# Ordering of the Vector engine's PSUM reads in the rotary-embedding and q/k-norm loop

A Trainium2 kernel in raw Bass, reviewed for correctness before it was run.

## The reference

~~~python
import math
import jax, jax.numpy as jnp
from jax import lax
import numpy as np
D_MODEL = 2048
BATCH = 1
SEQ = 256
DEPTH = 1
N_HEADS = 8
HEAD_DIM = 128
ATTN_W = N_HEADS * HEAD_DIM
MOBA_BLOCK = 256
MOBA_TOPK = 3
Q_CHUNK = 64
POOL_WINDOWS = (2, 4, 8, 16)
POOL_GROUPS = len(POOL_WINDOWS)
POOL_W = 1024
POOL_GW = POOL_W // POOL_GROUPS
IN_W = 3 * ATTN_W + POOL_W
N_BRANCH = 2
D_FF = 5632
CONV_W = 3
ROPE_THETA = 10000.0
EPS = 1e-6
NEG = -1e30
kernel_name = "hybrid_moba_pool_convffn_block"
def rmsnorm(x, g):
    x32 = x.astype(jnp.float32)
    y = x32 * lax.rsqrt(jnp.mean(x32 * x32, axis=-1, keepdims=True) + EPS)
    return (y * g.astype(jnp.float32)).astype(x.dtype)
def modulate(h, shift, scale):
    return h * (1 + scale[:, None, :]) + shift[:, None, :]
def rope(t, pos):
    half = t.shape[-1] // 2
    inv = ROPE_THETA ** (-jnp.arange(half, dtype=jnp.float32) / half)
    ang = pos.astype(jnp.float32)[:, None] * inv[None, :]
    cos, sin = jnp.cos(ang), jnp.sin(ang)
    t32 = t.astype(jnp.float32)
    t1, t2 = t32[..., :half], t32[..., half:]
    return jnp.concatenate([t1 * cos - t2 * sin, t2 * cos + t1 * sin], axis=-1).astype(t.dtype)
def moba_attention(q, k, v):
    B, H, S, hd = q.shape
    nb = -(-S // MOBA_BLOCK)
    pad = nb * MOBA_BLOCK - S
    k_blk = jnp.pad(k, ((0, 0), (0, 0), (0, pad), (0, 0))).reshape(B, H, nb, MOBA_BLOCK, hd)
    v_blk = jnp.pad(v, ((0, 0), (0, 0), (0, pad), (0, 0))).reshape(B, H, nb, MOBA_BLOCK, hd)
    k_mean = jnp.mean(k_blk.astype(jnp.float32), axis=3)
    topk = min(MOBA_TOPK, nb)
    n_chunks = S // Q_CHUNK
    scale = hd ** -0.5
    b_idx = jnp.arange(B)[:, None, None, None]
    h_idx = jnp.arange(H)[None, :, None, None]
    blk_ids = jnp.arange(nb)
    def one_chunk(ci):
        q0 = ci * Q_CHUNK
        own = q0 // MOBA_BLOCK
        qc = lax.dynamic_slice_in_dim(q, q0, Q_CHUNK, axis=2).astype(jnp.float32) * scale
        qpos = q0 + jnp.arange(Q_CHUNK)
        gate = jnp.einsum('bhqd,bhnd->bhqn', qc, k_mean)
        gate = jnp.where(blk_ids[None, None, None, :] < own, gate, NEG)
        _, sel = lax.top_k(gate, topk)
        valid = sel < own
        k_sel = k_blk[b_idx, h_idx, sel].astype(jnp.float32)
        v_sel = v_blk[b_idx, h_idx, sel].astype(jnp.float32)
        s_sel = jnp.einsum('bhqd,bhqjkd->bhqjk', qc, k_sel)
        s_sel = jnp.where(valid[..., None], s_sel, NEG).reshape(B, H, Q_CHUNK, topk * MOBA_BLOCK)
        k_own = lax.dynamic_index_in_dim(k_blk, own, axis=2, keepdims=False).astype(jnp.float32)
        v_own = lax.dynamic_index_in_dim(v_blk, own, axis=2, keepdims=False).astype(jnp.float32)
        s_own = jnp.einsum('bhqd,bhkd->bhqk', qc, k_own)
        kpos = own * MOBA_BLOCK + jnp.arange(MOBA_BLOCK)
        s_own = jnp.where(kpos[None, :] <= qpos[:, None], s_own, NEG)
        p = jax.nn.softmax(jnp.concatenate([s_sel, s_own], axis=-1), axis=-1)
        p_sel = p[..., :topk * MOBA_BLOCK].reshape(B, H, Q_CHUNK, topk, MOBA_BLOCK)
        p_own = p[..., topk * MOBA_BLOCK:]
        o = (jnp.einsum('bhqjk,bhqjkd->bhqd', p_sel, v_sel)
             + jnp.einsum('bhqk,bhkd->bhqd', p_own, v_own))
        return o.astype(q.dtype)
    out = lax.map(one_chunk, jnp.arange(n_chunks))
    return out.transpose(1, 2, 0, 3, 4).reshape(B, H, S, hd)
def multiscale_pool(u, w_grp, ls):
    B, S, C = u.shape
    u32 = u.astype(jnp.float32)
    cs0 = jnp.concatenate([jnp.zeros((B, 1, C), jnp.float32), jnp.cumsum(u32, axis=1)], axis=1)
    t = jnp.arange(S)
    pooled = []
    for g, w in enumerate(POOL_WINDOWS):
        sl = cs0[..., g * POOL_GW:(g + 1) * POOL_GW]
        lag = jnp.concatenate([jnp.zeros((B, w - 1, POOL_GW), jnp.float32), sl[:, :S - w + 1]], axis=1)
        cnt = jnp.minimum(t + 1, w).astype(jnp.float32)[None, :, None]
        pooled.append((sl[:, 1:] - lag) / cnt)
    d = (jnp.concatenate(pooled, axis=-1) - u32).astype(u.dtype).reshape(B, S, POOL_GROUPS, POOL_GW)
    mixed = jnp.einsum('bsgc,gcd->bsgd', d, w_grp).reshape(B, S, C)
    return mixed * ls
def hybrid_mixer(h, pos, w_in, q_norm_g, k_norm_g, w_pool_grp, pool_scale,
                 w_attn_br, w_pool_br, w_gate, b_gate, w_o):
    B, S, _ = h.shape
    proj = h @ w_in
    q = proj[..., :ATTN_W]
    k = proj[..., ATTN_W:2 * ATTN_W]
    v = proj[..., 2 * ATTN_W:3 * ATTN_W]
    u = proj[..., 3 * ATTN_W:]
    to_heads = lambda t: t.reshape(B, S, N_HEADS, HEAD_DIM).transpose(0, 2, 1, 3)
    q = rope(rmsnorm(to_heads(q), q_norm_g), pos)
    k = rope(rmsnorm(to_heads(k), k_norm_g), pos)
    v = to_heads(v)
    attn = moba_attention(q, k, v).transpose(0, 2, 1, 3).reshape(B, S, ATTN_W)
    y_attn = attn @ w_attn_br
    y_pool = multiscale_pool(u, w_pool_grp, pool_scale) @ w_pool_br
    gates = jax.nn.sigmoid(h @ w_gate + b_gate)
    merged = gates[..., :D_MODEL] * y_attn + gates[..., D_MODEL:] * y_pool
    return merged @ w_o
def conv_glu_ffn(h, w_up, conv_w, conv_b, w_down):
    S = h.shape[1]
    up = h @ w_up
    up_pad = jnp.pad(up, ((0, 0), (CONV_W - 1, 0), (0, 0)))
    conv = conv_b + sum(conv_w[j] * up_pad[:, j:j + S] for j in range(CONV_W))
    a, b = conv[..., :D_FF], conv[..., D_FF:]
    return (jax.nn.silu(a) * b) @ w_down
def setup_inputs(seed: int = 0) -> dict:
    key = jax.random.key(seed)
    ks = jax.random.split(key, 20)
    nrm = lambda k, shape, s: jax.random.normal(k, shape, jnp.float32) * s
    L = DEPTH
    return {
        "x": nrm(ks[0], (BATCH, SEQ, D_MODEL), 1.0),
        "c": nrm(ks[1], (BATCH, D_MODEL), 1.0),
        "w_ada": nrm(ks[2], (L, D_MODEL, 6 * D_MODEL), 0.1 * D_MODEL ** -0.5),
        "b_ada": nrm(ks[3], (L, 6 * D_MODEL), 0.02),
        "norm_mix_g": 1.0 + nrm(ks[4], (L, D_MODEL), 0.02),
        "w_in": nrm(ks[5], (L, D_MODEL, IN_W), D_MODEL ** -0.5),
        "q_norm_g": 1.0 + nrm(ks[6], (L, HEAD_DIM), 0.02),
        "k_norm_g": 1.0 + nrm(ks[7], (L, HEAD_DIM), 0.02),
        "w_pool_grp": nrm(ks[8], (L, POOL_GROUPS, POOL_GW, POOL_GW), POOL_GW ** -0.5),
        "pool_scale": 1.0 + nrm(ks[9], (L, POOL_W), 0.02),
        "w_attn_br": nrm(ks[10], (L, ATTN_W, D_MODEL), ATTN_W ** -0.5),
        "w_pool_br": nrm(ks[11], (L, POOL_W, D_MODEL), POOL_W ** -0.5),
        "w_gate": nrm(ks[12], (L, D_MODEL, N_BRANCH * D_MODEL), D_MODEL ** -0.5),
        "b_gate": nrm(ks[13], (L, N_BRANCH * D_MODEL), 0.02),
        "w_o": nrm(ks[14], (L, D_MODEL, D_MODEL), D_MODEL ** -0.5),
        "norm_ffn_g": 1.0 + nrm(ks[15], (L, D_MODEL), 0.02),
        "w_up": nrm(ks[16], (L, D_MODEL, 2 * D_FF), D_MODEL ** -0.5),
        "conv_w": nrm(ks[17], (L, CONV_W, 2 * D_FF), CONV_W ** -0.5),
        "conv_b": nrm(ks[18], (L, 2 * D_FF), 0.02),
        "w_down": nrm(ks[19], (L, D_FF, D_MODEL), D_FF ** -0.5),
    }
def reference(x, c, w_ada, b_ada, norm_mix_g, w_in, q_norm_g, k_norm_g, w_pool_grp,
              pool_scale, w_attn_br, w_pool_br, w_gate, b_gate, w_o, norm_ffn_g,
              w_up, conv_w, conv_b, w_down):
    S = x.shape[1]
    pos = jnp.arange(S)
    for l in range(DEPTH):
        mod = jax.nn.silu(c) @ w_ada[l] + b_ada[l]
        sh1, sc1, g1, sh2, sc2, g2 = jnp.split(mod, 6, axis=-1)
        h = modulate(rmsnorm(x, norm_mix_g[l]), sh1, sc1)
        x = x + g1[:, None, :] * hybrid_mixer(
            h, pos, w_in[l], q_norm_g[l], k_norm_g[l], w_pool_grp[l], pool_scale[l],
            w_attn_br[l], w_pool_br[l], w_gate[l], b_gate[l], w_o[l])
        h = modulate(rmsnorm(x, norm_ffn_g[l]), sh2, sc2)
        x = x + g2[:, None, :] * conv_glu_ffn(h, w_up[l], conv_w[l], conv_b[l], w_down[l])
    return x
_drawn_inputs = setup_inputs
def setup_inputs(seed=0):
    import zlib
    import numpy as np
    out = dict(_drawn_inputs(seed))
    spreads = {}
    factors = {'b_ada': 3.54,
     'norm_mix_g': 8.0,
     'q_norm_g': 8.0,
     'k_norm_g': 8.0,
     'pool_scale': 28.126,
     'w_attn_br': 7.155,
     'w_gate': 4.617,
     'b_gate': 40.801,
     'norm_ffn_g': 24.214,
     'conv_b': 26.253}
    for name, (base, spread) in spreads.items():
        noise = np.random.default_rng([zlib.crc32(name.encode()), seed]).standard_normal(out[name].shape)
        drawn = base * np.exp(spread * noise) if base else spread * noise
        out[name] = __import__('jax').numpy.asarray(drawn.astype(out[name].dtype))
    for name, factor in factors.items():
        out[name] = (out[name] * factor).astype(out[name].dtype)
    return out
~~~

## The kernel before

This version failed with a data race:

~~~text
PsumBankConflict: PSUM bank conflict (core 0): DVE READ(bank0) and the earlier Activation READ(bank0) both use PSUM bank 0, partitions 0-31, and nothing orders them: the earlier instruction is Activation instruction #141 and engine DVE is only synchronized with Activation instructions through #136. Two engines may not access one 2048-byte PSUM bank within the same 32-partition quadrant at the same time, reads included and whether or not their bytes overlap (here partitions 0-127 on Activation and 0-127 on DVE): the bank is one single-ported RAM per partition and the hardware does not arbitrate. On trn2 the NEFF runs to completion and NRT reports TRAINIUM_NC_ERROR_TYPE_PSUM_COLLISION (NRT_EXEC_COMPLETED_WITH_ERR, code 1004), a colliding read can return corrupted data and a colliding Activation or DVE write is mostly dropped; measured for every pairing of a PE write, an Activation read or write and a DVE read or write in one block, clean across quadrants and across banks. Order the two with a semaphore wait, or put them on different banks. (neuron-cc's scheduler fences such pairs, in a pass concourse does not run; Tile serializes the accesses to each PSUM bank.)
Prior Instruction I-1161 : ACT Activation wait:S[rope_mm]>=1 out=[dt.float32@rt_85_set:[[512, 128], [1, 256]]] in=[dt.float32@bank0_set+256:[[512, 128], [1, 256]], dt.float32@eps_57_set:[[1, 128], [1, 1]], 0.0078125, 0] func=ActivationFunctionType.Sqrt  update:S[rope_rt]++1
[cut]
~~~

Parts that the change does not touch are left out, as marked.

~~~python
from contextlib import ExitStack
import concourse.bass as bass
import numpy as np
from concourse import mybir
F32 = mybir.dt.float32
F32R = mybir.dt.float32r
ALU = mybir.AluOpType
ACT = mybir.ActivationFunctionType
AX = mybir.AxisListType
P = 128
SEQ = 256
D = 2048
DT = D // P
HEADS = 8
HD = 128
POOL_WINDOWS = (2, 4, 8, 16)
PT = 1024 // P
FF = 5632
FT = FF // P
EPS = 1e-6
NEG = -1e30
SCALE = float(HD) ** -0.5
COLS = 512
GT = COLS // P
LOAD_T = 4
CHUNK_T = 2
RAW_SLOTS = 4
CHUNK_SLOTS = 4
PAD = max(POOL_WINDOWS)
QW = P + SEQ
PC_C, PC_GMIX, PC_BADA = 0, 16, 32
PC_GFFN, PC_PSCALE, PC_BGATE, PC_QG, PC_KG = 128, 144, 152, 184, 185
PC_CONV = [256, 384, 512, 640]
FF2T = 2 * FT
PBLOCK_ROWS = [128, 58, FF2T, FF2T, FF2T, FF2T]
# ... lines 36 to 75 left out
PH_U = Phase(None, 1, 4, (1, 0))
PH_QK = Phase(PH_U, 2, 4, (1, 0))
PH_V = Phase(PH_QK, 1, 4, (1, 0))
PH_GATE = Phase(PH_V, 4, 4, (1, 0))
PH_BR = Phase(PH_GATE, 4, 2, (0, 0))
PH_WO = Phase(PH_BR, 2, 4, (1, 1))
PH_UP = Phase(PH_WO, 11, 4, (0, 0))
PH_DOWN = Phase(PH_UP, 2, 11, (1, 1))
# ... lines 84 to 98 left out
def build_block(nc, x, c, w_ada, b_ada, norm_mix_g, w_in, q_norm_g, k_norm_g, w_pool_grp,
# ... lines 100 to 102 left out
    with ctx:
# ... lines 104 to 111 left out
        def sem(name):
            return ctx.enter_context(nc.semaphore(name))
# ... lines 114 to 169 left out
        bank = [ctx.enter_context(nc.psum_tensor(f"bank{n}", [P, 512], F32)) for n in range(8)]
# ... lines 171 to 190 left out
        d_ready = sem("d_ready")
        rope_in, rope_mm, rope_rt, rope_out = sem("rope_in"), sem("rope_mm"), sem("rope_rt"), sem("rope_out")
        s_mm, max_ready, exp_ready, probs_ready = sem("s_mm"), sem("max_ready"), sem("exp_ready"), sem("probs_ready")
        pt_mm, pt_ready, o_mm, o_hi, attn_ready = sem("pt_mm"), sem("pt_ready"), sem("o_mm"), sem("o_hi"), sem("attn_ready")
# ... lines 195 to 283 left out
        def _(act):
# ... lines 285 to 300 left out
            def halves(ph, it, g, half):
                G = ph.group(it, g)
# ... lines 303 to 359 left out
            def rope_root(i):
                act.wait_ge(rope_mm, i + 1)
                if i >= 2:
                    act.wait_ge(rope_out, i - 1)
                nc.scalar.activation(rt[:, i % 2, :], bank[i % 8][:, SEQ:2 * SEQ], ACT.Sqrt, bias=eps[:, 0:1],
                                     scale=1.0 / HD).then_inc(rope_rt, 1)
            act.wait_ge(d_ready, 1)
            act.wait_ge(sum_ready, PH_QK.group_end * GT)
# ... lines 368 to 397 left out
                    act.wait_ge(o_mm, HEADS)
                    act.wait_ge(probs_ready, HEADS)
                nc.scalar.activation(poolT[:, o, 0:SEQ], bank[6 + o % 2][:, 0:SEQ], ACT.Copy,
                                     scale=par[:, PC_PSCALE + o:PC_PSCALE + o + 1]).then_inc(mix_hi, 1)
            def sigmoids(it, g):
                for ft in range(GT):
                    act.wait_ge(sum_ready, it * (2 * GT) + ((PH_GATE.group0 + g) * GT + ft + 1))
                    t = it * GT + (g * DT + ft)
                    nc.scalar.activation(gates[:, bass.ds(t, 1), :], gates[:, bass.ds(t, 1), :], ACT.Sigmoid,
                                         bias=par[:, bass.ds(t + PC_BGATE, 1)]).then_inc(gate_ready, 1)
            with act.Fori(0, 4) as it:
                rest(PH_GATE, it, 0)
                head(PH_GATE, it, 1)
                halves(PH_GATE, it, 0, half_a)
                sigmoids(it, 0)
                rest(PH_GATE, it, 1)
                head(PH_GATE, it + 1, 0)
                halves(PH_GATE, it, 1, half_a)
                sigmoids(it, 1)
            with act.Fori(0, 4) as it:
                head(PH_BR, it, 1)
                halves(PH_BR, it, 0, half_a)
                head(PH_BR, it + 1, 0)
                halves(PH_BR, it, 1, half_a)
                for ft in range(GT):
                    act.wait_ge(merge_sum, it * GT + (ft + 1))
                    nc.scalar.activation(hT[:, bass.ds(it * GT + ft, 1), 0:SEQ], y_sum[:, ft:ft + 1, :],
                                         ACT.Copy).then_inc(merge_hi, 1)
            with act.Fori(0, 2) as it:
                for g in range(2):
                    rest(PH_WO, it, g)
                    head(PH_WO, it + g, 1 - g)
                    halves(PH_WO, it, g, half_a)
                    for ft in range(GT):
                        act.wait_ge(x1_ready, it * (2 * GT) + (g * GT + ft + 1))
                        nc.scalar.activation(sq_x1[:, ft:ft + 1, :], xT[:, bass.ds(it * (2 * GT) + (g * GT + ft), 1), :],
                                             ACT.Square).then_inc(sq1_ready, 1)
            act.dma_start(x1_spill.rearrange("p (t n) -> p t n", n=SEQ), xT[:, :, :]).then_inc(spilled, 16)
            act.wait_ge(ss_mm, 2)
            nc.scalar.activation(rs_x[:, :], bank[0][:, 0:SEQ], ACT.Sqrt, bias=eps[:, 0:1], scale=1.0 / D).then_inc(rt_ready, 1)
            norm_hi(DT, ADA_SH2 * GT, t_x1)
            act.wait_ge(spilled, 16)
            def tap2(it, g):
                for ft in range(GT):
                    act.wait_ge(sum_ready, it * (2 * GT) + ((PH_UP.group0 + g) * GT + ft + 1))
                    t = it * GT + (g * FT + ft)
                    dst = conv_a if g == 0 else conv_b_
                    nc.scalar.activation(dst[:, ft:ft + 1, :], up_pad[:, ft:ft + 1, 2:], ACT.Identity,
                                         bias=par[:, bass.ds(t + PC_CONV[3], 1)],
                                         scale=par[:, bass.ds(t + PC_CONV[2], 1)]).then_inc(tap2_ready, 1)
            with act.Fori(0, 11) as it:
                rest(PH_UP, it, 0)
                head(PH_UP, it, 1)
                halves(PH_UP, it, 0, half_b)
                tap2(it, 0)
                for ft in range(GT):
                    act.wait_ge(taps_ready, it * (2 * GT) + (ft + 1))
                    nc.scalar.activation(conv_a[:, ft, :], conv_a[:, ft, :], ACT.Silu).then_inc(silu_a, 1)
                rest(PH_UP, it, 1)
                head(PH_UP, it + 1, 0)
                halves(PH_UP, it, 1, half_b)
                tap2(it, 1)
                for ft in range(GT):
                    act.wait_ge(glu_ready, it * GT + (ft + 1))
                    nc.scalar.activation(actT[:, bass.ds(it * GT + ft, 1), 0:SEQ], conv_b_[:, ft:ft + 1, :],
                                         ACT.Copy).then_inc(act_hi, 1)
            act.wait_ge(chunk_used, PH_UP.chunk_end)
            act.dma_start(x2T[:, :, :], x1_spill.rearrange("p (t n) -> p t n", n=SEQ)).then_inc(x1_back, 16)
            for it in range(2):
                for g in range(2):
                    rest(PH_DOWN, it, g)
                    if it + g < 2:
                        head(PH_DOWN, it + g, 1 - g)
                    halves(PH_DOWN, it, g, half_b)
            for G in range(4):
                act.wait_ge(out_mm, G + 1)
                nc.scalar.activation(out_tok[:, G, 0, :], bank[2 * G][:, :], ACT.Copy).then_inc(act_step, 1)
                act.wait_ge(act_step, G + 1)
                act.dma_start(out[0, 0:P, G * COLS:(G + 1) * COLS], out_tok[:, G, 0, :]).then_inc(stored, 16)
            for G in range(4):
                act.wait_ge(out_copied, G + 1)
                act.dma_start(out[0, P:2 * P, G * COLS:(G + 1) * COLS], out_tok[:, G, 1, :]).then_inc(stored, 16)
            act.wait_ge(stored, 8 * 16)
        @block.vector
        def _(dve):
            step = Tally(dve_step)
            def link(ins):
                step.inc(ins)
                dve.wait_ge(dve_step, step.value())
            def lo_chunk(ph, it, g, c):
                pos = ph.pos(g, "main", c * CHUNK_T // LOAD_T)
                t0, sc = (c % 2) * CHUNK_T, ph.chunk_slot(g, c)
                dve.wait_ge(hi_ready, ph.chunk(it, g, c) + 1)
                nc.vector.tensor_tensor(w_lo[:, sc, :, :], raw[:, ph.slot(it, pos), t0:t0 + CHUNK_T, :],
                                        w_hi[:, sc, :, :].bitcast(F32), ALU.subtract).then_inc(half_used, 1)
            def ada_load(q, slot, landed, sums):
                dve.wait_ge(raw_full[slot], landed)
                if q == 0 and sums is not None:
                    dve.wait_ge(ada_sum, sums)
                for t in range(LOAD_T):
                    k = q * LOAD_T + t
                    w, s = raw[:, slot, t, :], silu_c[:, k:k + 1]
                    if k == 0:
                        ins = nc.vector.tensor_scalar(ada_acc[:, :], w, s, None, ALU.mult)
                    else:
                        ins = nc.vector.scalar_tensor_tensor(out=ada_acc[:, :], in0=w, scalar=s, in1=ada_acc[:, :],
                                                             op0=ALU.mult, op1=ALU.add)
                    if t < LOAD_T - 1:
                        link(ins)
                    else:
                        ins.then_inc(half_used, 2)
            def mod_store(sums, w, b):
                dve.wait_ge(ada_sum, sums)
                nc.vector.tensor_tensor(mod[:, bass.ds(w * GT, GT)], bank[b][:, 0:GT],
                                        par[:, bass.ds(w * GT + PC_BADA, GT)], ALU.add).then_inc(mod_ready, 1)
            def head(ph, it, g, ada=None):
                for c in range(4):
                    lo_chunk(ph, it, g, c)
                    if c == 2 and ada:
                        mod_store(*ada)
            def rest(ph, it, g):
                for kind, n in ph.order(g)[2:]:
                    pos = ph.pos(g, kind, n)
                    if kind == "main":
                        lo_chunk(ph, it, g, 2 * n)
                        lo_chunk(ph, it, g, 2 * n + 1)
                    else:
                        if n:
                            dve.wait_ge(half_used, ph.used(it, pos, 0))
                        ada_load(n, ph.slot(it, pos), ph.landed(it, pos),
                                 it * sum(ph.ada) + (ph.ada0 + ph.ada[0] * g))
            def sums(ph, it, g, dst, half, then=None):
                for ft in range(GT):
                    dve.wait_ge(half_ready, it * (2 * GT) + ((ph.group0 + g) * GT + ft + 1))
                    nc.vector.tensor_tensor(dst(ft), bank[4 * g + ft][:, 0:SEQ], half[:, ft, :], ALU.add).then_inc(sum_ready, 1)
                    if then:
                        dve.wait_ge(sum_ready, it * (2 * GT) + ((ph.group0 + g) * GT + ft + 1))
                        then(ft)
            def norm(first, gain, scale, buf):
                dve.wait_ge(rt_ready, 1 if first == 0 else 2)
                link(nc.vector.reciprocal(rs_x[:, :], rs_x[:, :]))
                link(nc.vector.scalar_tensor_tensor(out=scale_a[:, :], in0=mod[:, scale:scale + DT], scalar=1.0,
                                                    in1=par[:, gain:gain + DT], op0=ALU.add, op1=ALU.mult))
                def lo(t):
                    shift = (ADA_SH1 if first == 0 else ADA_SH2) * GT + t
                    dve.wait_ge(h_hi, first + t + 1)
                    nc.vector.scalar_tensor_tensor(out=hT[:, t, SEQ:], in0=buf[:, t % 2, :], scalar=mod[:, shift:shift + 1],
                                                   in1=hT[:, t, 0:SEQ].bitcast(F32), op0=ALU.add,
                                                   op1=ALU.subtract).then_inc(h_ready, 1)
                for t in range(DT):
                    if t >= 2:
                        dve.wait_ge(h_ready, first + t - 1)
                    nc.vector.scalar_tensor_tensor(out=buf[:, t % 2, :], in0=xT[:, t, :], scalar=scale_a[:, t:t + 1],
                                                   in1=rs_x[:, :], op0=ALU.mult, op1=ALU.mult).then_inc(t_ready, 1)
                    if t >= 1:
                        lo(t - 1)
                lo(DT - 1)
            for b in range(8):
                dve.wait_ge(sqx_ready, b + 1)
                sq2 = sq_x[:, b % 2, :]
                if b == 0:
                    nc.vector.tensor_tensor(ss_x[:, :], sq2[:, 0:SEQ], sq2[:, SEQ:], ALU.add).then_inc(sqx_used, 1)
                else:
                    dve.wait_ge(sqx_used, b)
                    link(nc.vector.tensor_tensor(ss_x[:, :], ss_x[:, :], sq2[:, 0:SEQ], ALU.add))
                    nc.vector.tensor_tensor(ss_x[:, :], ss_x[:, :], sq2[:, SEQ:], ALU.add).then_inc(sqx_used, 1)
            dve.wait_ge(silu_ready, 1)
            dve.wait_ge(par_ready, 2)
            def ada_group(it, first):
                for q in range(LOAD_T):
                    if not (first and q == 0):
                        dve.wait_ge(half_used, it * 8 + 2 * q)
                    ada_load(q, q, it * 16 + 16, None if first else it)
                mod_store(it + 1, it, 0)
            ada_group(0, True)
            with dve.Fori(1, 8) as it:
                step.enter(it, 12, 1)
                ada_group(it, False)
                step.leave(7)
            dve.wait_ge(mod_ready, 8)
            norm(0, PC_GMIX, ADA_SC1 * GT, t_x)
            head(PH_U, 0, 0)
            for g in range(2):
                rest(PH_U, 0, g)
                head(PH_U if g == 0 else PH_QK, 0, 1 - g, (PH_U.ada0 + 1, ADA_SC2, 4) if g == 0 else None)
                sums(PH_U, 0, g, lambda ft: u_pad[:, g * GT + ft, PAD:], half_a)
            with dve.Fori(0, 2) as it:
                step.enter(it, 12)
                for g in range(2):
                    rest(PH_QK, it, g)
                    head(PH_QK, it + g, 1 - g, (it + PH_QK.ada0 + 1, it + (ADA_SC2 + 1), 4) if g == 0 else None)
                    sums(PH_QK, it, g, lambda ft: qk[:, bass.ds(it * GT + (HEADS * g + ft), 1), :].rearrange("p a n -> p (a n)"), half_a)
                step.leave(2)
            for g in range(2):
                rest(PH_V, 0, g)
                head(PH_V if g == 0 else PH_GATE, 0, 1 - g, (PH_V.ada0 + 1, ADA_SC2 + 3, 4) if g == 0 else None)
                dve.wait_ge(half_ready, (PH_V.group0 + g + 1) * GT)
                nc.vector.tensor_copy(v_tok[:, 1, g * COLS:(g + 1) * COLS], bank[4 * g + 1][:, :]).then_inc(sum_ready, GT)
            dve.wait_ge(d_ready, 1)
            for i in range(2 * HEADS):
                dve.wait_ge(rope_mm, i + 1)
                link(nc.vector.tensor_tensor(ra[:, :], tg[:, i % 4, :], rope_c[:, 0:SEQ], ALU.mult))
                link(nc.vector.tensor_tensor(rb[:, :], bank[i % 8][:, 0:SEQ], rope_c[:, SEQ:2 * SEQ], ALU.mult))
                link(nc.vector.tensor_tensor(ra[:, :], ra[:, :], rb[:, :], ALU.add))
                dve.wait_ge(rope_rt, i + 1)
                link(nc.vector.reciprocal(rr[:, :], rt[:, i % 2, :]))
                nc.vector.tensor_tensor(qk[:, i, :], ra[:, :], rr[:, :], ALU.mult).then_inc(rope_out, 1)
                dve.wait_ge(rope_out, i + 1)
            for i in range(HEADS + 2):
                if i < HEADS:
                    dve.wait_ge(s_mm, i + 1)
                    if i >= 2:
                        dve.wait_ge(pt_mm, i - 1)
                    pr, st = probs[:, i % 2, :], stat[:, i % 2, :]
                    link(nc.vector.tensor_tensor(pr, bank[i % 2][:, 0:QW], mask[:, :], ALU.add))
                    link(nc.vector.reduce_max(st[:, 0:1], pr[:, 0:P], AX.X))
                    link(nc.vector.reduce_max(st[:, 1:2], pr[:, P:QW], AX.X))
                    nc.vector.tensor_scalar(st[:, 2:4], st[:, 0:2], -SCALE, None, ALU.mult).then_inc(max_ready, 1)
                    dve.wait_ge(exp_ready, i + 1)
                    link(nc.vector.reciprocal(st[:, 6:8], st[:, 4:6]))
                    nc.vector.tensor_scalar(pr[:, 0:P], pr[:, 0:P], st[:, 6:7], None, ALU.mult)
                    nc.vector.tensor_scalar(pr[:, P:QW], pr[:, P:QW], st[:, 7:8], None, ALU.mult).then_inc(probs_ready, 1)
                h = i - 2
                if h >= 0:
                    dve.wait_ge(o_hi, h + 1)
                    nc.vector.tensor_tensor(attnT[:, h, SEQ:], bank[4 + h % 2][:, 0:SEQ], attnT[:, h, 0:SEQ].bitcast(F32),
                                            ALU.subtract).then_inc(attn_ready, 1)
            for o in range(PT):
                dve.wait_ge(mix_hi, o + 1)
                nc.vector.scalar_tensor_tensor(out=poolT[:, o, SEQ:], in0=bank[6 + o % 2][:, 0:SEQ],
                                               scalar=par[:, PC_PSCALE + o:PC_PSCALE + o + 1],
                                               in1=poolT[:, o, 0:SEQ].bitcast(F32), op0=ALU.mult,
                                               op1=ALU.subtract).then_inc(pool_ready, 1)
            with dve.Fori(0, 4) as it:
                step.enter(it, 12)
                for g in range(2):
                    rest(PH_GATE, it, g)
                    head(PH_GATE, it + g, 1 - g, (it + (PH_GATE.ada0 + 1), it + ADA_SH2, 4) if g == 0 else None)
                    sums(PH_GATE, it, g, lambda ft: gates[:, bass.ds(it * GT + (g * DT + ft), 1), :].rearrange("p a n -> p (a n)"), half_a)
                step.leave(4)
            dve.wait_ge(gate_ready, 2 * DT)
            with dve.Fori(0, 4) as it:
                step.enter(it, 2 * GT)
                for g in range(2):
                    head(PH_BR, it + g, 1 - g)
                    y = y_attn if g == 0 else y_sum
                    def gated(ft):
                        gate = gates[:, bass.ds(it * GT + (g * DT + ft), 1), :].rearrange("p a n -> p (a n)")
                        link(nc.vector.tensor_tensor(y[:, ft, :], y[:, ft, :], gate, ALU.mult))
                        if g == 1:
                            nc.vector.tensor_tensor(y[:, ft, :], y[:, ft, :], y_attn[:, ft, :], ALU.add).then_inc(merge_sum, 1)
                    sums(PH_BR, it, g, lambda ft: y[:, ft, :], half_a, gated)
                for ft in range(GT):
                    dve.wait_ge(merge_hi, it * GT + (ft + 1))
                    t = bass.ds(it * GT + ft, 1)
                    nc.vector.tensor_tensor(hT[:, t, SEQ:], y_sum[:, ft:ft + 1, :], hT[:, t, 0:SEQ].bitcast(F32),
                                            ALU.subtract).then_inc(merged_ready, 1)
                dve.wait_ge(merged_ready, it * GT + GT)
                step.leave(4)
            link(nc.vector.memset(ss_x[:, :], 0.0))
            with dve.Fori(0, 2) as it:
                step.enter(it, 2 * 12)
                for g in range(2):
                    rest(PH_WO, it, g)
                    head(PH_WO, it + g, 1 - g,
                         (it * 2 + (PH_WO.ada0 + g + 1), it * 2 + (ADA_G1 + g), 4 * (1 - g)))
                    def residual(ft):
                        t = bass.ds(it * (2 * GT) + (g * GT + ft), 1)
                        if ft == 0:
                            dve.wait_ge(mod_ready, it * 2 + (PH_WO.ada0 + g + 1))
                        nc.vector.scalar_tensor_tensor(
                            out=xT[:, t, :], in0=y_sum[:, ft:ft + 1, :],
                            scalar=mod[:, bass.ds(it * (2 * GT) + (ADA_G1 * GT + g * GT + ft), 1)],
                            in1=xT[:, t, :], op0=ALU.mult, op1=ALU.add).then_inc(x1_ready, 1)
                    sums(PH_WO, it, g, lambda ft: y_sum[:, ft, :], half_a, residual)
                    for ft in range(GT):
                        dve.wait_ge(sq1_ready, it * (2 * GT) + (g * GT + ft + 1))
                        nc.vector.tensor_tensor(ss_x[:, :], ss_x[:, :], sq_x1[:, ft, :], ALU.add).then_inc(ss_ready, 1)
                        dve.wait_ge(ss_ready, it * (2 * GT) + (g * GT + ft + 1))
                step.leave(2)
            dve.wait_ge(mod_ready, ADA_G2)
            norm(DT, PC_GFFN, ADA_SC2 * GT, t_x1)
            dve.wait_ge(spilled, 16)
            link(nc.vector.memset(up_pad[:, :, 0:2], 0.0))
            def taps(it, g):
                dst = conv_a if g == 0 else conv_b_
                def tap(ft, j):
                    w = par[:, bass.ds(it * GT + (PC_CONV[j] + g * FT + ft), 1)]
                    return nc.vector.scalar_tensor_tensor(out=dst[:, ft, :], in0=up_pad[:, ft, j:j + SEQ], scalar=w,
                                                          in1=dst[:, ft, :], op0=ALU.mult, op1=ALU.add)
                for ft in range(GT):
                    dve.wait_ge(tap2_ready, it * (2 * GT) + (g * GT + ft + 1))
                    step.inc(tap(ft, 1))
                for ft in range(GT):
                    dve.wait_ge(dve_step, step.value() - (GT - 1 - ft))
                    tap(ft, 0).then_inc(taps_ready, 1)
                dve.wait_ge(taps_ready, it * (2 * GT) + (g + 1) * GT)
            with dve.Fori(0, 11) as it:
                step.enter(it, 2 * GT)
                for g in range(2):
                    rest(PH_UP, it, g)
                    head(PH_UP, it + g, 1 - g)
                    sums(PH_UP, it, g, lambda ft: up_pad[:, ft, 2:], half_b)
                    taps(it, g)
                for ft in range(GT):
                    dve.wait_ge(silu_a, it * GT + (ft + 1))
                    nc.vector.tensor_tensor(conv_b_[:, ft, :], conv_b_[:, ft, :], conv_a[:, ft, :],
                                            ALU.mult).then_inc(glu_ready, 1)
                for ft in range(GT):
                    dve.wait_ge(act_hi, it * GT + (ft + 1))
                    t = bass.ds(it * GT + ft, 1)
                    nc.vector.tensor_tensor(actT[:, t, SEQ:], conv_b_[:, ft:ft + 1, :], actT[:, t, 0:SEQ].bitcast(F32),
                                            ALU.subtract).then_inc(act_ready, 1)
                dve.wait_ge(act_ready, it * GT + GT)
                step.leave(11)
            for it in range(2):
                for g in range(2):
                    G = 2 * it + g
                    rest(PH_DOWN, it, g)
                    store = (PH_DOWN.ada0 + G + 1, ADA_G2 + G, 4 * (1 - g))
                    if G < 3:
                        head(PH_DOWN, it + g, 1 - g, store)
                    else:
                        mod_store(*store)
                    def residual2(ft):
                        t = G * GT + ft
                        if t == 0:
                            dve.wait_ge(x1_back, 16)
                        if ft == 0:
                            dve.wait_ge(mod_ready, PH_DOWN.ada0 + G + 1)
                        nc.vector.scalar_tensor_tensor(
                            out=x2T[:, t, :], in0=conv_a[:, ft, :], scalar=mod[:, ADA_G2 * GT + t:ADA_G2 * GT + t + 1],
                            in1=x2T[:, t, :], op0=ALU.mult, op1=ALU.add).then_inc(x2_ready, 1)
                    if G:
                        dve.wait_ge(x2_ready, G * GT)
                    sums(PH_DOWN, it, g, lambda ft: conv_a[:, ft, :], half_b, residual2)
            for G in range(4):
                dve.wait_ge(out_mm, G + 1)
                nc.vector.tensor_copy(out_tok[:, G, 1, :], bank[2 * G + 1][:, :]).then_inc(out_copied, 1)
        @block.tensor
        def _(pe):
            def main_chunk(ph, it, g, c, x, value=False):
                n_chunks, sc = ph.body_chunks // 2, ph.chunk_slot(g, c)
                pos = ph.pos(g, "main", c * CHUNK_T // LOAD_T)
                pe.wait_ge(half_used, ph.used(it, pos, c % 2 + 1))
                for t in range(CHUNK_T):
                    k = c * CHUNK_T + t
                    first, final = k == 0, k == n_chunks * CHUNK_T - 1
                    if value:
                        for tok in range(2):
                            b = bank[4 * g + tok]
                            hi, lo = (x[:, k, o + tok * P:o + (tok + 1) * P] for o in (0, SEQ))
                            nc.tensor.matmul(b[:, :], hi, w_hi[:, sc, t, :], start=first, stop=False)
                            nc.tensor.matmul(b[:, :], hi, w_lo[:, sc, t, :], start=False, stop=False)
                            last = nc.tensor.matmul(b[:, :], lo, w_hi[:, sc, t, :], start=False, stop=final)
                        continue
                    for ft in range(GT):
                        b = bank[4 * g + ft]
                        hi, lo = (w[:, sc, t, ft * P:(ft + 1) * P] for w in (w_hi, w_lo))
                        if t == 0:
                            nc.tensor.matmul(b[:, :], hi, x[:, k, :], start=first, stop=False)
                            last = nc.tensor.matmul(b[:, 0:SEQ], lo, x[:, k, 0:SEQ], start=False, stop=False)
                        else:
                            nc.tensor.matmul(b[:, 0:SEQ], lo, x[:, k, 0:SEQ], start=False, stop=False)
                            last = nc.tensor.matmul(b[:, :], hi, x[:, k, :], start=False, stop=final)
                last.then_inc(chunk_used, 1)
            def ada_reduce(b):
                for ft in range(GT):
                    last = nc.tensor.matmul(bank[b][:, ft:ft + 1], ada_acc[:, ft * P:(ft + 1) * P], ones[:, 0:1],
                                            start=True, stop=True)
                last.then_inc(ada_sum, 1)
            def group(ph, it, g, x, value=False, ready=None):
                if ph is not PH_U:
                    pe.wait_ge(sum_ready, it * (2 * GT) + (ph.group0 + g - 1) * GT)
                pe.wait_ge(mod_ready, it * sum(ph.ada) + (ph.ada0 + sum(ph.ada[:g])))
                n_chunks = ph.body_chunks // 2
                for c in range(n_chunks):
                    if ready:
                        ready(c)
                    if c == n_chunks - 1 and ph.ada[g]:
                        pe.wait_ge(half_used, ph.used(it, ph.pos(g, "ada", 3), 2))
                        if ph is not PH_U:
                            pe.wait_ge(sum_ready, it * (2 * GT) + (ph.group0 + g) * GT)
                        ada_reduce(4 * (1 - g))
                    main_chunk(ph, it, g, c, x, value)
            pe.wait_ge(square_in, 16)
            pe.wait_ge(par_in, 12 * 16)
            nc.tensor.transpose(bank[7][:, 0:P], par_rows[:, 0, :], ident).then_inc(par_mm, 1)
            pe.wait_ge(x_in, 16)
            for b in range(8):
                if b == 7:
                    pe.wait_ge(par_ready, 1)
                for n in range(4):
                    t, tok = 2 * b + n // 2, n % 2
                    last = nc.tensor.transpose(bank[b][:, n * P:(n + 1) * P], x_tok[:, tok, t * P:(t + 1) * P], ident)
                last.then_inc(xt_mm, 1)
            pe.wait_ge(xt_ready, 8)
            for n in range(1, 6):
                r = PBLOCK_ROWS[n]
                b, o = (bank[5], (n - 1) * P) if n < 5 else (bank[6], 0)
                last = nc.tensor.transpose(b[:, o:o + r], par_rows[0:r, n, :], ident[0:r, 0:r])
            last.then_inc(par_mm, 1)
            pe.wait_ge(sqx_used, 8)
            nc.tensor.matmul(bank[4][:, 0:SEQ], ones, ss_x[:, :], start=True, stop=True).then_inc(ss_mm, 1)
            for it in range(8):
# ... lines 803 to 815 left out
            for i in range(2 * HEADS):
# ... lines 817 to 819 left out
                nc.tensor.matmul(bank[i % 8][:, 0:SEQ], rope_c[:, 2 * SEQ:], tg[:, i % 4, :], start=True, stop=True)
                nc.tensor.matmul(bank[i % 8][:, SEQ:], ones, sq[:, i % 4, :], start=True, stop=True).then_inc(rope_mm, 1)
            pe.wait_ge(rope_out, 2 * HEADS)
            for i in range(HEADS + 2):
# ... lines 824 to 884 left out
_INS = ["x", "c", "w_ada", "b_ada", "norm_mix_g", "w_in", "q_norm_g", "k_norm_g", "w_pool_grp", "pool_scale",
        "w_attn_br", "w_pool_br", "w_gate", "b_gate", "w_o", "norm_ffn_g", "w_up", "conv_w", "conv_b", "w_down"]
def shape_constants():
# ... lines 888 to 894 left out
    rope = np.concatenate([np.tile(np.cos(ang), (2, 1)), np.tile(np.sin(ang), (2, 1)), turn], 1).astype(np.float32)
# ... lines 896 to 900 left out
def kernel(**inputs):
# ... lines 902 to 907 left out
    for name, a in given.items():
        arrays[f"in_{name}"] = a
        args.append(nc.dram_tensor(f"in_{name}", a.shape, mybir.dt.from_np(a.dtype), kind="ExternalInput").ap())
    args.append(nc.dram_tensor("out", (1, SEQ, D), F32, kind="ExternalOutput").ap())
    args.append(nc.dram_tensor("x1_spill", (P, DT * SEQ), F32, kind="Internal").ap())
# ... lines 913 to 916 left out
~~~

## The change

For each of the 16 q and k heads, TensorE puts the rotated vector in the first half of a PSUM bank and the sum of squares in the second half. ScalarE takes the square root of the second half and VectorE combines the first half with cos, sin and the reciprocal root. The change makes VectorE start a head only when ScalarE has signalled its root through `rope_rt`, so the two engines no longer read one bank at the same time. The later wait on `rope_rt` is then redundant and is dropped, as is the wait on `rope_mm`.

~~~diff
--- before.py
+++ after.py
@@ -594,13 +594,12 @@
                 dve.wait_ge(half_ready, (PH_V.group0 + g + 1) * GT)
                 nc.vector.tensor_copy(v_tok[:, 1, g * COLS:(g + 1) * COLS], bank[4 * g + 1][:, :]).then_inc(sum_ready, GT)
             dve.wait_ge(d_ready, 1)
             for i in range(2 * HEADS):
-                dve.wait_ge(rope_mm, i + 1)
+                dve.wait_ge(rope_rt, i + 1)
                 link(nc.vector.tensor_tensor(ra[:, :], tg[:, i % 4, :], rope_c[:, 0:SEQ], ALU.mult))
                 link(nc.vector.tensor_tensor(rb[:, :], bank[i % 8][:, 0:SEQ], rope_c[:, SEQ:2 * SEQ], ALU.mult))
                 link(nc.vector.tensor_tensor(ra[:, :], ra[:, :], rb[:, :], ALU.add))
-                dve.wait_ge(rope_rt, i + 1)
                 link(nc.vector.reciprocal(rr[:, :], rt[:, i % 2, :]))
                 nc.vector.tensor_tensor(qk[:, i, :], ra[:, :], rr[:, :], ALU.mult).then_inc(rope_out, 1)
                 dve.wait_ge(rope_out, i + 1)
             for i in range(HEADS + 2):
~~~

## The check

The check is the build for the chip, then a run in the instruction-level simulator with its race detector on. The run must end, and the outputs must be finite and agree with the reference within bounds. The ways it can end:

A. it passes
B. a data race: two accesses to the same memory (SBUF, PSUM or DRAM) that nothing orders, a PSUM bank conflict among them
C. a semaphore race: a wait that different increments can meet, or an increment or clear that is not ordered with a wait and can change what the wait sees
D. deadlock or hang: instructions wait on each other for ever, whether the build finds the cycle, the simulator stops, or the run times out
E. NaN or inf turns up in an output or on the way
F. wrong values: finite, but they differ from the reference by more than the check allows
G. a read of memory that was never written or still holds another tile's data, or an access out of bounds
H. the build refuses the kernel: no space, an operand or instruction that the hardware rules do not allow, or a check of the builder such as low-precision accumulation
I. the chip stops the program with an error

## The review, before the run

**Rope bank, the reported conflict.** The Trainium skill's page "PSUM — Partial Sum Buffer" says that two engines may not touch one bank in the same quadrant together, reads included.
- ScalarE reads `bank[i % 8][:, SEQ:2 * SEQ]` and increments `rope_rt` on that activation.
- VectorE now runs `dve.wait_ge(rope_rt, i + 1)` before it reads `bank[i % 8][:, 0:SEQ]`. The two reads are ordered for every i from 0 to 15.

**The lost `rope_mm` wait.** `rope_root(i)` begins with `act.wait_ge(rope_mm, i + 1)`, so `rope_rt >= i + 1` implies that both matmuls of head i are complete. `rope_mm` sits on the second matmul, and matmuls complete in order. The write of `tg` reaches VectorE by the same chain.

**Deadlock.** VectorE already needed `rope_rt >= i + 1` before its `rope_out` increment, so no new edge runs from `rope_rt` to `rope_out`.
- ScalarE's root i waits for `rope_out >= i - 1`, which is VectorE trip i-2.
- Trip i-2 needs only root i-2, so there is no cycle.
- If the left-out part of ScalarE waits on `rope_out` for `tg` slots, the condition is the same as before.

**Counts.** `rope_rt` gets 16 increments and the last wait asks for 16. There are still four `link` calls per trip, so `dve_step` does not shift. No increment moved.

**Reuse.**
- `rt[:, i % 2, :]` is rewritten by root i+2, which waits for `rope_out >= i + 1`.
- Bank reuse at i+8 depends on left-out PE waits, which this change can only make safer.
- The score matmuls follow `pe.wait_ge(rope_out, 2 * HEADS)`.

**Other banks read by both ScalarE and VectorE.** The old run stopped at bank 0, an early rope trip, so later places may not have been judged.
- `sums` waits for `half_ready` per `ft` before reading `bank[4 * g + ft]`. This covers U, QK, GATE, BR, WO, UP and DOWN.
- In the V phase and the final copies the two engines read different banks: `4 * g` against `4 * g + 1` (ScalarE's side partly left out), and `2 * G` against `2 * G + 1`.
- Attention output: VectorE waits for `o_hi >= h + 1` before `bank[4 + h % 2]`.
- Pool mix: VectorE waits for `mix_hi >= o + 1` before `bank[6 + o % 2]`.
- Scores: the visible reader of `bank[i % 2]` is VectorE alone.

**TensorE writes against reads.**
- `group` waits until the group two back is summed.
- `ada_reduce(4 * (1 - g))` waits for the previous group's sums, and the next group waits for `mod_ready`.
- For GATE, the `sum_ready` wait covers only V. However, chunks 4 to 7 of its first group need `half_used` from VectorE's `rest`, which follows the pool loop. Banks 4 to 7 are therefore drained before `ada_reduce(4)` and group 1.
- For the second norm, the `ss_ready` increments come after `mod_store` has read bank 0. ScalarE reads that bank before `rt_ready`, which precedes `h_ready`.

**Loop tallies.** Increments per trip match `step.enter`: 12 for one ada group, 24 in WO, 8 in BR and 8 in UP. The ada groups sum to 8+1+2+1+4+4+4 = 24, which is six modulation vectors of four column groups each.

**Numerics and memory.** Operands, operations and their order within VectorE are unchanged. No shape, dtype, allocation or write changes.

**Least trust.** The left-out part of the attention section deserves it: the transpose banks and PE's waits before reusing the score, output and mix banks. A second bank conflict could sit there, although the visible handshakes follow one consistent pattern.

Chances: A 0.79, B 0.11, C 0.01, D 0.02, E 0.01, F 0.03, G 0.01, H 0.01, I 0.01.

Forecast: A.

## The result

The version passed the check.

## Why

**What the failing run decides.** The earlier version stopped with `DVE READ(bank0) and the earlier Activation READ(bank0) both use PSUM bank 0`. The printed prior instruction is an Activation with `func=ActivationFunctionType.Sqrt`, input `bank0_set+256`, waiting on `rope_mm` and updating `rope_rt`. That is the activation in `rope_root`. Bank 0 and the first slot of `rt` fit i = 0 and i = 8; the printed wait `S[rope_mm]>=1` is `i + 1` for i = 0, so the conflict involves the first trip.

Both engines had been released by the same event. ScalarE waited with `act.wait_ge(rope_mm, i + 1)` and VectorE with `dve.wait_ge(rope_mm, i + 1)`. They read different halves of the bank, but the rule goes by bank and quadrant, not by bytes.

**The pair now.** VectorE begins each trip with `dve.wait_ge(rope_rt, i + 1)`. The increment sits on the Sqrt itself, so it fires when ScalarE has finished reading the second half. VectorE's read of `bank[i % 8][:, 0:SEQ]` comes after that. While VectorE is on trip i, ScalarE can reach at most root i+1, because root i+2 needs `rope_out` at i+1. Root i+1 reads bank (i+1) % 8, another bank.

**Dropping the `rope_mm` wait.** ScalarE waits for `rope_mm` before the Sqrt, so `rope_rt >= i + 1` implies `rope_mm >= i + 1`. The `rope_mm` increment is on the second matmul of the head, and matmuls complete in program order (the Trainium skill, "TensorE: Matmul & The Clock Gate"). Both halves are therefore written. The orderings of the old loop all remain, and one is added.

**Dropping the later `rope_rt` wait.** It asked for the same value as the new first wait, so `rt[:, i % 2, :]` is still complete before the reciprocal.

**No cycle.** Root i waits for `rope_out` at i-1, which trips 0 to i-2 supply. Each of those needs no root later than its own, and in `rope_root` roots 0 and 1 do not wait on `rope_out`.

**Counts.** `rope_rt` still gets 16 increments against a last wait of 16. The trip keeps four `link` calls, so `dve_step` does not shift.

**Slips that would break it (not run).**
- Waiting for `rope_rt` at i would leave the Sqrt of trip i unordered with VectorE's read, and the reciprocal could take the old contents of the `rt` slot.
- Deleting the later wait while keeping `rope_mm` at the top would leave both the bank and `rt` unordered.
- Turning the order round by making root i wait for `rope_out` at i+1 would hang. In `rope_root` that wait would stand before the Sqrt that raises `rope_rt`. In VectorE's trip the `rope_rt` wait stands before the `rope_out` increment. Each would wait for the other.

**Later banks.** The failing run says nothing about code after the conflict. The passing run covers it: the visible handshake `dve.wait_ge(mix_hi, o + 1)` already puts ScalarE's read before VectorE's read of the same bank. `dve.wait_ge(o_hi, h + 1)` has the same form, but the increment of `o_hi` stands in lines left out.

**Not settled.** Neither run shows how much time the lost overlap costs. TensorE's guards on reuse of the rope banks at i+8 stand in lines left out, so only the pass supports them. No run shows whether moving the wait to just before the bank read would also have passed.

## On a chip

The added order is a semaphore wait on the completion of the Sqrt, which by the skill page "PSUM — Partial Sum Buffer" is what keeps two engines off one bank, so no collision between these two reads is expected on a chip. The skill page "ScalarE: Activation LUTs" measures Sqrt off by up to 58 ULP over [1, 2) and gives it a loose budget; nothing shown compares this kernel's output or its speed on a chip.

## The review in hindsight

The forecast was right. The deciding step was the implication chain: `rope_rt >= i + 1` follows from a Sqrt that itself waited for `rope_mm >= i + 1`, so one wait replaces two and loses no order. The second useful step was the observation that VectorE already needed `rope_rt` before raising `rope_out`, so moving the wait up adds no edge between those two semaphores and cannot close a cycle.

The review also asked whether the earlier failure had hidden later conflicts, and went through the other banks that ScalarE and VectorE both read. That was the right place to leave the remaining probability, since the old run could not speak for that code.

The statement "The old run stopped at bank 0, an early rope trip" agrees with the message: the printed wait `S[rope_mm]>=1` belongs to i = 0. The conclusion drawn from it, that later places may not have been judged, was sound.

## What to carry to other kernels

When two engines read different column halves of one PSUM bank in the same partitions, a shared wait on the producer does not order them against each other, and reads alone are enough for a conflict. Let one engine wait for a semaphore raised by the other's read itself. Before removing waits in such a repair, show that the remaining wait implies each removed one, and check that the new order does not run against a slot-reuse wait in the other engine.
